# Hybrid layer: SSM and mLSTM token mixer followed by mixture-of-experts

A Trainium2 kernel in raw Bass, and a series of changes to it. Each change is traced through the code, then its result is given.

The kernel runs one hybrid block on 256 tokens as hand-written programs for sync, pool, scalar, vector and tensor, ordered against one another by named semaphores. Sync streams weight chunks through a six-slot ring. Tensor transposes `x` into PSUM, vector and scalar scale it into `xnT`, and tensor then forms 28 channel products that alternate between `B[6]` and `B[7]`, while vector and scalar finish the convolution and the gates. State-space and LSTM heads follow, their outputs are normalised and projected back into `x`, and a router picks four of 32 experts per token. Expert results accumulate in `B[0]` to `B[3]` before the final norm and the store.

## The inputs

The reference program's inputs, by name, type and shape:

~~~text
x: float32 [1, 256, 1024]
norm_mix_w: float32 [1, 1024]
w_in: float32 [1, 1024, 6688]
conv_w: float32 [1, 4, 1536]
conv_b: float32 [1, 1536]
dt_bias: float32 [1, 16]
a_log: float32 [1, 16]
d_skip: float32 [1, 16]
ssm_norm_w: float32 [1, 1024]
lstm_i_bias: float32 [1, 8]
lstm_f_bias: float32 [1, 8]
lstm_norm_w: float32 [1, 1024]
w_out: float32 [1, 2048, 1024]
norm_ffn_w: float32 [1, 1024]
w_router: float32 [1, 1024, 32]
b_router: float32 [1, 32]
w_gate_up: float32 [1, 32, 1024, 2048]
b_gate_up: float32 [1, 32, 2048]
w_down: float32 [1, 32, 1024, 1024]
b_down: float32 [1, 32, 1024]
norm_final_w: float32 [1024]
~~~

## The kernel

This version passes the check below. Parts that the changes do not touch are left out, as marked.

~~~python
import concourse.bass as bass
from concourse import mybir
from contextlib import ExitStack
P = 128
D = 1024
T = 256
TT = T // P
KT = D // P
H_SSM, HD_SSM = 16, 64
H_LSTM, HD_LSTM = 8, 128
W_SSM = H_SSM * HD_SSM
CONV_DIM = 1536
CONV_W = 4
NCH = CONV_DIM // P
XT_TILES = W_SSM // P
IN_DIM = 6688
COL_Z, COL_XBC, COL_DT = 0, 1024, 2560
COL_Q, COL_K, COL_V, COL_O, COL_I = 2576, 3600, 4624, 5648, 6672
NE = 32
TOPK = 4
FF = 1024
LIMIT, ALPHA = 7.0, 1.702
EPS = 1e-6
SL = 64
NBLK = T // SL
NV = NE * NBLK
MAXOVER = 16
SLOTS = 6
SLOTW = 4096
CW = SLOTW // KT
IN_COLS = ([COL_XBC + CW * i for i in range(3)] + [c + CW * i for c in (COL_Q, COL_K, COL_V, COL_Z, COL_O)
                                                   for i in range(2)])
NQK = NCH + 2 * H_LSTM
N_IN = len(IN_COLS)
I_GT, I_XS, I_CB = NCH + 3, NCH + 4, NCH + 6
N_OUT = 4
N_MIX = N_IN + N_OUT
CPE = 6
RSQRT_D = 1.0 / D
QK_SCALE = float(HD_LSTM) ** -0.5
BIG = 1e30
def hybrid_block(nc, x_d, norm_mix_w, w_in, conv_w, conv_b, dt_bias, a_log, d_skip, ssm_norm_w,
                 lstm_i_bias, lstm_f_bias, lstm_norm_w, w_out, norm_ffn_w, w_router, b_router,
                 w_gate_up, b_gate_up, w_down, b_down, norm_final_w, out_d):
    f32, bf16, i32, u32 = mybir.dt.float32, mybir.dt.bfloat16, mybir.dt.int32, mybir.dt.uint32
    ALU, ACT, AX = mybir.AluOpType, mybir.ActivationFunctionType, mybir.AxisListType
    V, S, G, E = nc.vector, nc.scalar, nc.gpsimd, nc.tensor
    ctx = ExitStack()
    with ctx:
        def sb(name, shape, dt=f32):
            return ctx.enter_context(nc.sbuf_tensor(name, shape, dt))
        def sem(name):
            return ctx.enter_context(nc.semaphore(name))
# ... lines 54 to 69 left out
        VW = HD_LSTM + 1
# ... lines 71 to 74 left out
        raw = sb("raw", [P, 3, CONV_W - 1 + T])
        csig = sb("csig", [P, 2, T])
        cbm = sb("cbm", [P, 2, 3 * P])
        dec = sb("dec", [P, 3, 3 * P])
        au = sb("au", [P, 2, 4, TT, P])
        auf = au[:, :, :, :, :].rearrange("p a b c d -> p (a b c d)")
        scr = auf.rearrange("p (t d) -> p t d", t=TT)
        small = sb("small", [P, KT, 32])
        wr = sb("wr", [P, KT, NE])
        NVEC = CONV_W * NCH + NCH + 3 * KT
        vecs = sb("vecs", [NVEC, P])
        vecT = sb("vecT", [P, NVEC])
        OFF_CB = CONV_W * NCH
        OFF_SN, OFF_LN, OFF_FN = (OFF_CB + NCH + KT * i for i in range(3))
        nfw = vecT[:, OFF_FN:OFF_FN + KT]
        nmr = sb("nmr", [KT, P])
        nmw = sb("nmw", [P, KT])
        dtb = sb("dtb", [P, H_SSM])
        alog = sb("alog", [P, H_SSM])
        dsk = sb("dsk", [P, H_SSM])
        br = sb("br", [P, NE])
        ifb = sb("ifb", [H_LSTM, 2])
        ident = sb("ident", [P, P])
        identb = sb("identb", [P, P], bf16)
        negm = sb("negm", [P, P], bf16)
# ... lines 100 to 107 left out
        ipart = sb("ipart", [P, 1])
        vmod = sb("vmod", [P, 1])
        thr = sb("thr", [P, 1])
        epst = sb("epst", [P, 1])
        st = sb("st", [P, 32])
        XS, YS, HS, FS = 0, 6, 12, 18
        junk = csig[:, :, :].rearrange("p a (b d) -> p a b d", b=2)
        ls = sb("ls", [P, 6, TT, H_LSTM])
        rb = sb("rb", [P, T])
        dsp = sb("dsp", [P, 7, 32])
        fsp = qT[:, :, :].rearrange("p a b -> p (a b)")[0:H_LSTM, 0:7 * T].rearrange("h (r t) -> h r t", r=7)
        dtt = sb("dtt", [P, TT, H_SSM])
        at = sb("at", [P, TT, H_SSM])
        r0 = sb("r0", [P, H_SSM])
        gates = kT[:, :, :].rearrange("p a b -> p (a b)")[0:H_LSTM, 0:7 * T].rearrange("h (r t) -> h r t", r=7)
        negG = sb("negG", [H_LSTM, T])
        agT = sb("agT", [P, 2, TT, H_LSTM])
        XT = convf[:, 0:512]
# ... lines 126 to 147 left out
        tabf = sb("tabf", [1, 2 * MAXOVER + 1])
        tab = sb("tab", [1, 2 * MAXOVER + 1], i32)
        B = [ctx.enter_context(nc.psum_tensor(f"bank{i}", [P, 512], f32)) for i in range(8)]
        ybank = [[B[0], B[1]], [B[2], B[3]]]
        hg, hu, outb, xb = B[4], B[5], B[6], B[7]
        s_x = [sem(f"x_loaded{t}") for t in range(TT)]
        s_nm, s_small, s_vec, s_par = sem("norm_mix_loaded"), sem("small_loaded"), sem("vecs_loaded"), sem("params_loaded")
        s_bias, s_wfin, s_out = sem("biases_loaded"), sem("final_weight_loaded"), sem("output_stored")
        full = [sem(f"slot_full{i}") for i in range(SLOTS)]
        used = sem("chunks_used")
        c_pool, c_eps, c_id, c_consts = sem("pool_chain"), sem("eps_ready"), sem("ident_ready"), sem("consts_ready")
        s_rms, s_rx, s_xT, s_xnv, s_xna, s_rbp, s_rb = (sem(n) for n in (
            "x_rms", "x_rstd", "xT_psum", "xnT_by_dve", "xnT_by_act", "rstd_row_psum", "rstd_row"))
        s_nmp, s_nmw, s_vps, s_vecT = sem("norm_mix_psum"), sem("norm_mix_ready"), sem("vecs_psum"), sem("vecT_ready")
        s_sml, s_spin, s_spln, s_expa, s_at, s_gh, s_em, s_gtp, s_gte, s_au = (sem(n) for n in (
            "small_projected", "softplus_in", "softplus_ln", "exp_a_log", "a_ready", "gates_by_head",
            "exp_neg_m", "gates_psum", "gates_by_token", "au_ready"))
        s_pj, s_pe, s_pa, s_raw, s_cv, s_cs, s_cd = (sem(n) for n in (
            "proj_psum", "proj_evicted_by_dve", "proj_evicted_by_act", "raw_ready", "conv_sum", "conv_sigmoid",
            "conv_done"))
        s_xsp, s_xse, s_cbp, s_cbe, s_seg, s_dec, s_m, s_y, s_yev = (sem(n) for n in (
            "xs_psum", "xs_evicted", "cb_psum", "cb_evicted", "seg_psum", "ssd_decay", "ssd_weights",
            "ssd_y_psum", "ssd_y_evicted"))
# ... lines 171 to 185 left out
        def chain(engine, semaphore):
            count = [0]
            def link(ins):
                count[0] += 1
                ins.then_inc(semaphore, 1)
                engine.wait_ge(semaphore, count[0])
            return link
        def slot_of(g):
            return g % SLOTS
        def fills(g):
            return 16 * (g // SLOTS + 1)
        w_in_v = w_in[0].rearrange("(j p) n -> p j n", p=P)
        w_out_v = w_out[0].rearrange("(j p) n -> p j n", p=P)
        wgu_v = w_gate_up[0].rearrange("e (j p) n -> e p j n", p=P)
        wdn_v = w_down[0].rearrange("e (j p) n -> e p j n", p=P)
        block = ctx.enter_context(nc.Block())
        @block.sync
        def _(sp):
            sp.dma_start(nmr[:, :], norm_mix_w[0].rearrange("(c p) -> c p", p=P)).then_inc(s_nm, 16)
            for t in range(TT):
                sp.dma_start(x[:, t, :], x_d[0, t * P:(t + 1) * P, :]).then_inc(s_x[t], 16)
            def mixer_chunk_used(g):
                if g < 7:
                    sp.wait_ge(s_pj, 4 * (g + 1))
                elif g < N_IN:
                    sp.wait_ge(s_pj, 28 + 2 * (g - 6))
                else:
                    sp.wait_ge(*((used, 1), (s_opa, 1), (used, 2), (s_op, 2))[g - N_IN])
            for g in range(N_MIX):
                if g >= SLOTS:
                    mixer_chunk_used(g - SLOTS)
                if g < N_IN:
                    c = IN_COLS[g]
                    dst = ring[:, slot_of(g), :].rearrange("p (j n) -> p j n", j=KT)
                    sp.dma_start(dst, w_in_v[:, :, c:c + CW]).then_inc(full[slot_of(g)], 16)
                    if g == 0:
                        sp.dma_start(small[:, :, 0:16], w_in_v[:, :, COL_DT:COL_DT + 16]).then_inc(s_small, 16)
                        sp.dma_start(small[:, :, 16:32], w_in_v[:, :, COL_I:COL_I + 16]).then_inc(s_small, 16)
                else:
                    k = g - N_IN
                    dst = ring[:, slot_of(g), :].rearrange("p (j n) -> p j n", j=4)
                    sp.dma_start(dst, w_out_v[:, 4 * k:4 * k + 4, :]).then_inc(full[slot_of(g)], 16)
            def load_expert(m, e, first=False):
                for c in range(CPE):
                    s = (N_MIX + c) % SLOTS
                    if first:
                        mixer_chunk_used(N_MIX + c - SLOTS)
                    elif c == 3:
                        sp.wait_ge(s_gu, m)
                    elif c == 5:
                        sp.wait_ge(s_dn, m)
                    else:
                        sp.wait_ge(used, 4 * m + (-1, 0, 1, 0, 2)[c])
                    if c < 4:
                        src = wgu_v[bass.ds(e, 1), :, 2 * c:2 * c + 2, :].rearrange("e p j n -> (e p) j n")
                        dst = ring[:, s, :].rearrange("p (j n) -> p j n", j=2)
                        sp.dma_start(dst, src).then_inc(full[s], 16)
                    else:
                        src = wdn_v[bass.ds(e, 1), :, 4 * (c - 4):4 * (c - 4) + 4, :].rearrange("e p j n -> (e p) j n")
                        dst = ring[:, s, :].rearrange("p (j n) -> p j n", j=4)
                        sp.dma_start(dst, src).then_inc(full[s], 16)
            load_expert(0, 0, first=True)
            with sp.Fori(1, NE) as n:
                load_expert(n, n)
            sp.wait_ge(s_tab, 1)
            over = sp.value_load(tab[0:1, 2 * MAXOVER:2 * MAXOVER + 1], min_val=0, max_val=MAXOVER - 1)
            with sp.If(over > 0):
                with sp.Fori(0, over) as i:
                    e = sp.value_load(tab[0:1, bass.ds(i + MAXOVER, 1)], min_val=0, max_val=NE - 1)
                    load_expert(i + NE, e)
            sp.wait_ge(s_fin, 1)
            sp.dma_start(out_d[0, 0:P, :], fin[:, 0, :]).then_inc(s_out, 16)
            sp.wait_ge(s_fin, 2)
            sp.dma_start(out_d[0, P:T, :], fin[:, 1, :]).then_inc(s_out, 16)
            sp.wait_ge(s_out, 32)
        @block.gpsimd
        def _(pool):
            link = chain(pool, c_pool)
            G.memset(epst[:, :], EPS).then_inc(c_eps, 1)
            link(G.memset(ident[:, :], 0.0))
            G.affine_select(out=ident[:, :], in_=ident[:, :], compare_op=ALU.not_equal, fill=1.0, base=0,
                            pattern=[[-1, P]], channel_multiplier=1).then_inc(c_id, 1)
            for m, val in ((identb, 0.0), (negm, 0.0), (tri_le, 1.0), (tri_gt, 1.0), (tri_lt, 1.0), (selall, 0.0)):
                last = G.memset(m[:], val)
            link(last)
            G.memset(ones[:, :], 1.0)
            def diagonal(m, op, fill, channel, pattern, base=0):
                return G.affine_select(out=m, in_=m, compare_op=op, fill=fill, base=base, pattern=pattern,
                                       channel_multiplier=channel)
            diagonal(identb[:, :], ALU.not_equal, 1.0, 1, [[-1, P]])
            diagonal(negm[:, :], ALU.is_ge, -BIG, -1, [[1, P]])
            diagonal(tri_le[:, :], ALU.is_ge, 0.0, -1, [[1, P]])
            diagonal(tri_lt[:, :], ALU.is_gt, 0.0, -1, [[1, P]])
            diagonal(tri_gt[:, :], ALU.is_gt, 0.0, 1, [[-1, P]])
            diagonal(selall[:, :, :], ALU.not_equal, 1.0, 1, [[0, NBLK], [-1, NE]])
            G.memset(raw[:, :, 0:CONV_W - 1], 0.0)
            G.iota(islot[:, :, :], pattern=[[0, 2], [1, SL]], base=1, channel_multiplier=0,
                   allow_small_or_imprecise_dtypes=True)
            G.iota(ie[:, :], pattern=[[1, NE]], base=0, channel_multiplier=0, allow_small_or_imprecise_dtypes=True)
            link(G.iota(ipart[:, :], pattern=[[0, 1]], base=0, channel_multiplier=1,
                        allow_small_or_imprecise_dtypes=True))
            for b in range(NBLK):
                rows = slice(b * NE, (b + 1) * NE)
                link(G.memset(thr[rows, :], float(b * SL) if b else BIG))
                link(G.iota(vmod[rows, :], pattern=[[0, 1]], base=0, channel_multiplier=1,
                            allow_small_or_imprecise_dtypes=True))
            G.memset(v1[:, :, :, HD_LSTM:VW], 1.0).then_inc(c_consts, 1)
            pool.wait_ge(s_at, 1)
            for g in range(4):
                if g >= 2:
                    pool.wait_ge(s_seg, 4 * (g - 1))
                for t in range(TT):
                    G.tensor_tensor(au[:, g % 2, :, t, :],
                                    tri_gt[:, :].unsqueeze(1).broadcast_to([P, 4, P]),
                                    at[:, t, 4 * g:4 * g + 4].unsqueeze(2).broadcast_to([P, 4, P]),
                                    ALU.mult).then_inc(s_au, 1)
            pool.wait_ge(s_yg, 1)
            pool.wait_ge(s_num, H_LSTM)
            link(G.memset(biases, 0.0))
            pool.dma_start(biases[0:NE, 0:2 * FF], b_gate_up[0]).then_inc(s_bias, 16)
            pool.dma_start(biases[0:NE, 2 * FF:3 * FF], b_down[0]).then_inc(s_bias, 16)
            pool.wait_ge(s_op, 2)
            pool.dma_start(wfin, norm_final_w.unsqueeze(0).broadcast_to([P, D])).then_inc(s_wfin, 16)
        @block.scalar
        def _(ac):
            ac.dma_start(vecs[0:OFF_CB, :], conv_w[0].rearrange("w (c p) -> (w c) p", p=P)).then_inc(s_vec, 16)
            for off, rows, v in ((OFF_CB, NCH, conv_b), (OFF_SN, KT, ssm_norm_w), (OFF_LN, KT, lstm_norm_w),
                                 (OFF_FN, KT, norm_ffn_w)):
                ac.dma_start(vecs[off:off + rows, :], v[0].rearrange("(c p) -> c p", p=P)).then_inc(s_vec, 16)
            ac.dma_start(dtb[:, :], dt_bias.broadcast_to([P, H_SSM])).then_inc(s_par, 16)
            ac.dma_start(alog[:, :], a_log.broadcast_to([P, H_SSM])).then_inc(s_par, 16)
            ac.dma_start(dsk[:, :], d_skip.broadcast_to([P, H_SSM])).then_inc(s_par, 16)
            ac.dma_start(ifb[:, 0:1], lstm_i_bias.rearrange("a h -> h a")).then_inc(s_par, 16)
            ac.dma_start(ifb[:, 1:2], lstm_f_bias.rearrange("a h -> h a")).then_inc(s_par, 16)
            ac.dma_start(wr[:, :, :], w_router[0].rearrange("(j p) n -> p j n", p=P)).then_inc(s_par, 16)
            ac.dma_start(br[:, :], b_router.broadcast_to([P, NE])).then_inc(s_par, 16)
            link = chain(ac, c_act)
            def rms(dst, src):
                return S.activation(dst, src, ACT.Sqrt, scale=RSQRT_D, bias=epst[:, :])
            ac.wait_ge(c_eps, 1)
            ac.wait_ge(s_nmw, 1)
            for t in range(TT):
                ac.wait_ge(s_x[t], 16)
                link(S.activation(scr[:, t, :], x[:, t, :], ACT.Square, accum_out=st[:, XS + t:XS + t + 1]))
                ac.wait_ge(s_xT, 2 * t + 2)
                for j in range(4, KT):
                    S.activation(xnT[:, j, t * P:(t + 1) * P], B[2 * t + 1][:, (j - 4) * P:(j - 3) * P], ACT.Copy,
                                 scale=nmw[:, j:j + 1]).then_inc(s_xna, 1)
            rms(st[:, XS + 2:XS + 4], st[:, XS:XS + 2]).then_inc(s_rms, 1)
            def conv_sigmoid(c):
                ac.wait_ge(s_cv, c + 1)
                if c >= 2:
                    ac.wait_ge(s_cd, c - 1)
                S.activation(csig[:, c % 2, :], conv[:, c, :], ACT.Sigmoid).then_inc(s_cs, 1)
            for c in range(NCH):
                conv_sigmoid(c)
                if c == 4:
                    ac.wait_ge(s_par, 112)
                    S.activation(alog[:, :], alog[:, :], ACT.Exp).then_inc(s_expa, 1)
                    for i, sp_t in enumerate((dsp, fsp)):
# ... lines 346 to 348 left out
                if c == 7:
                    ac.wait_ge(s_gh, 1)
                    S.activation(gates[:, 6, :], gates[:, 4, :], ACT.Exp, scale=-1.0).then_inc(s_em, 1)
            ac.wait_ge(s_gte, 1)
            ac.wait_ge(s_rx, 1)
            def by_token_tile(n):
                half, t = (n % 4) // 2, n % 2
                bank = B[6 + n % 2]
                ac.wait_ge(s_pj, NQK + n + 1)
                if n < 4:
                    dst, bank = v1[:, t, 4 * half:4 * half + 4, 0:HD_LSTM], bank[:, :].rearrange("p (h d) -> p h d", h=4)
                else:
                    dst, bank = (z, og)[n // 4 - 1][:, t, half * 512:(half + 1) * 512], bank[:, :]
                S.activation(dst, bank, ACT.Copy, scale=st[:, XS + 4 + t:XS + 5 + t]).then_inc(s_pa, 1)
            for h in range(H_SSM):
                ac.wait_ge(s_seg, h + 1)
# ... lines 365 to 369 left out
                if h % 2:
                    by_token_tile(h // 2)
            ac.wait_ge(s_pa, 8)
            ac.wait_ge(s_seg, H_SSM)
            for t in range(TT):
                S.activation(scr[:, t, :], z[:, t, :], ACT.Sigmoid).then_inc(s_zs, 1)
            ac.wait_ge(s_y, H_SSM)
            for h in range(H_LSTM):
# ... lines 378 to 381 left out
                S.activation(dec[:, h % 3, 2 * P:3 * P], B[2 + h % 2][:, 2 * P:3 * P], ACT.Exp,
                             bias=agT[:, 0, 1, h:h + 1]).then_inc(s_ld, 1)
                if h % 2:
                    by_token_tile(8 + h // 2)
                    for hh in (h - 1, h):
                        ac.wait_ge(s_hl, hh + 1)
                        if hh >= 2:
                            ac.wait_ge(s_nsq, hh - 1)
                        for t in range(TT):
                            ins = S.activation(junk[:, hh % 2, t, :], hl[:, t, hh, :], ACT.Square,
                                               accum_out=ls[:, 1, t, hh:hh + 1])
                        ins.then_inc(s_nsq, 1)
                if h == 3:
                    ac.wait_ge(s_yg, 1)
                    for t in range(TT):
                        S.activation(scr[:, t, :], yssm[:, t, :], ACT.Square, accum_out=st[:, YS + t:YS + t + 1])
            def mixed(r):
                ac.wait_ge(s_mxp, r + 1)
                for jj in range(2):
                    c = 2 * r + jj
                    dst = mixA[:, c, :] if c < 8 else mixB[:, c - 8, :]
                    ins = S.activation(dst, B[4 + r % 2][:, jj * T:(jj + 1) * T], ACT.Copy,
                                       scale=vecT[:, OFF_SN + c:OFF_SN + c + 1])
                ins.then_inc(s_mxe, 1)
            mixed(0)
            mixed(1)
            ac.wait_ge(s_pa, 12)
            for t in range(TT):
                ins = S.activation(og[:, t, :], og[:, t, :], ACT.Sigmoid)
# ... lines 411 to 414 left out
            ac.wait_ge(s_lr, 1)
            S.activation(ls[:, 3, :, :], ls[:, 5, :, :], ACT.Sqrt, scale=1.0 / HD_LSTM, bias=epst[:, :]).then_inc(s_lm, 1)
            for r in range(4, 8):
                mixed(r)
            for t in range(TT):
                ac.wait_ge(s_h, t + 1)
                link(S.activation(scr[:, t, :], x[:, t, :], ACT.Square, accum_out=st[:, HS + t:HS + t + 1]))
                rms(st[:, HS + 2 + t:HS + 3 + t], st[:, HS + t:HS + t + 1]).then_inc(s_rm3, 1)
                ac.wait_ge(s_hTp, 2 * t + 2)
                for j in range(4, KT):
                    S.activation(hT[:, j, t * P:(t + 1) * P], B[5 + 2 * t][:, (j - 4) * P:(j - 3) * P], ACT.Copy,
                                 scale=nfw[:, j:j + 1]).then_inc(s_hTa, 1)
            for t in range(TT):
                ac.wait_ge(s_tp, t + 1)
                S.activation(sm[:, t, 0:4], top[:, t, 0:4], ACT.Exp, bias=sm[:, t, 4:5],
                             accum_out=sm[:, t, 5:6]).then_inc(s_se, 1)
            def expert(m):
                ac.wait_ge(s_g, m + 1)
                S.activation(sig, gmin, ACT.Sigmoid, scale=ALPHA).then_inc(s_sig, 1)
                ac.wait_ge(s_pt, m + 1)
                S.activation(PTg.rearrange("p t n -> p (t n)"), outb[:, 0:T], ACT.Copy).then_inc(s_ptg, 1)
                ac.wait_ge(s_atp, m + 1)
                S.activation(actT, hg[:, :], ACT.Copy).then_inc(s_aT, 1)
                ac.wait_ge(s_dn, m + 1)
                S.activation(outS, outb[:, :], ACT.Copy).then_inc(s_os, 1)
# ... lines 440 to 452 left out
                ins.then_inc(s_fsq, 1)
            ac.wait_ge(s_frm, 1)
            rms(st[:, FS + 6:FS + 8], st[:, FS + 4:FS + 6]).then_inc(s_fr, 1)
        @block.vector
        def _(ve):
            link = chain(ve, c_dve)
            ve.wait_ge(s_nmp, 1)
            V.tensor_copy(nmw[:, :], B[6][:, 0:KT]).then_inc(s_nmw, 1)
            ve.wait_ge(s_nmw, 1)
            def transposed(dst, bank, t, wgt, done):
                V.tensor_tensor(dst[:, 0:4, t * P:(t + 1) * P], bank[:, :].rearrange("p (j t) -> p j t", j=4),
                                wgt[:, 0:4].unsqueeze(2).broadcast_to([P, 4, P]), ALU.mult).then_inc(done, 1)
            for t in range(TT):
                ve.wait_ge(s_xT, 2 * t + 1)
                transposed(xnT, B[2 * t], t, nmw, s_xnv)
            ve.wait_ge(s_vps, 1)
            V.tensor_copy(vecT[:, :], B[4][:, 0:NVEC]).then_inc(s_vecT, 1)
            ve.wait_ge(s_vecT, 1)
            ve.wait_ge(s_rms, 1)
            V.reciprocal(st[:, XS + 4:XS + 6], st[:, XS + 2:XS + 4]).then_inc(s_rx, 1)
            ve.wait_ge(s_rbp, 1)
            V.tensor_copy(rb[:, :], B[5][:, T:2 * T]).then_inc(s_rb, 1)
            ve.wait_ge(s_rb, 1)
            ve.wait_ge(s_rx, 1)
            def softplus_inputs():
                ve.wait_ge(s_sml, 1)
                ve.wait_ge(s_par, 112)
                for t in range(TT):
                    V.scalar_tensor_tensor(dsp[:, 0, t * H_SSM:(t + 1) * H_SSM], B[5][:, t * H_SSM:(t + 1) * H_SSM],
# ... lines 482 to 501 left out
            def ssd_gates():
                V.tensor_copy(dtt[:, :, :].rearrange("p t h -> p (t h)"), dsp[:, 6, :])
                ve.wait_ge(s_expa, 1)
                V.scalar_tensor_tensor(at[:, :, :], dsp[:, 6, :].rearrange("p (t h) -> p t h", t=TT), -1.0,
                                       alog[:, :].unsqueeze(1).broadcast_to([P, TT, H_SSM]),
                                       ALU.mult, ALU.mult).then_inc(s_at, 1)
            def lstm_gates():
                V.memset(fsp[:, 5, :], -1.0)
                link(V.memset(fsp[:, 4, :], 1.0))
                link(V.tensor_tensor(fsp[:, 6, :], fsp[:, 6, :], fsp[:, 5, :], ALU.mult))
                link(V.tensor_tensor_scan(gates[:, 1, :], fsp[:, 4, :], fsp[:, 6, :], 0.0, ALU.mult, ALU.add))
                link(V.tensor_tensor(gates[:, 2, :], gates[:, 0, :], gates[:, 1, :], ALU.subtract))
                link(V.tensor_tensor_scan(gates[:, 3, :], gates[:, 2, :], gates[:, 2, :], 0.0, ALU.max, ALU.max))
                V.tensor_scalar(negG[:, :], gates[:, 3, :], -1.0, None, ALU.mult)
                V.tensor_tensor(gates[:, 4, :], gates[:, 1, :], gates[:, 3, :], ALU.add).then_inc(s_gh, 1)
            def conv_finish(c):
                ve.wait_ge(s_cs, c + 1)
                V.tensor_tensor(conv[:, c, :], conv[:, c, :], csig[:, c % 2, :], ALU.mult).then_inc(s_cd, 1)
            ve.wait_ge(c_consts, 1)
            for c in range(NCH):
                ve.wait_ge(s_pj, c + 1)
                if c >= 3:
                    ve.wait_ge(s_cv, c - 2)
                V.tensor_tensor(raw[:, c % 3, CONV_W - 1:], B[6 + c % 2][:, 0:T], rb[:, :], ALU.mult).then_inc(s_pe, 1)
                ve.wait_ge(s_pe, c + 1)
                def tap(w):
                    return raw[:, c % 3, w:w + T], vecT[:, w * NCH + c:w * NCH + c + 1]
# ... lines 529 to 546 left out
            conv_finish(NCH - 1)
            def gates_by_token():
                ve.wait_ge(s_gtp, 1)
                V.tensor_copy(agT[:, :, :, :].rearrange("p a t h -> p (a t h)"), B[5][:, 80:112])
                V.tensor_copy(r0[:, :], B[5][:, 64:80]).then_inc(s_gte, 1)
            def xs_by_token(b):
                t, half = b // 2, b % 2
                ve.wait_ge(s_xsp, b + 1)
                src = B[b][:, :].rearrange("p (h d) -> p h d", h=8)
                for dst, wgt in ((xd, dtt[:, t, 8 * half:8 * half + 8]), (yssm, dsk[:, 8 * half:8 * half + 8])):
                    ins = V.tensor_tensor(dst[:, t, half * 512:(half + 1) * 512].rearrange("p (h d) -> p h d", h=8),
                                          src, wgt.unsqueeze(2).broadcast_to([P, 8, HD_SSM]), ALU.mult)
                ins.then_inc(s_xse, 1)
            def cb_masked(g):
                ve.wait_ge(s_cbp, g + 1)
                V.tensor_tensor(cbm[:, g, 0:2 * P].rearrange("p (b n) -> p b n", b=2),
                                B[4 + g][:, 0:2 * P].rearrange("p (b n) -> p b n", b=2),
                                tri_le[:, :].unsqueeze(1).broadcast_to([P, 2, P]), ALU.mult)
                V.tensor_copy(cbm[:, g, 2 * P:3 * P], B[4 + g][:, 2 * P:3 * P]).then_inc(s_cbe, 1)
            for i in range(NCH, NQK):
                h = i - NCH
                ve.wait_ge(s_pj, i + 1)
                dst = qT[:, h, :] if h < H_LSTM else kT[:, h - H_LSTM, :]
                V.tensor_tensor(dst, B[6 + i % 2][:, 0:T], rb[:, :], ALU.mult).then_inc(s_pe, 1)
                if i == I_GT:
                    gates_by_token()
                if i == I_XS:
                    for b in range(4):
                        xs_by_token(b)
                if i == I_CB:
                    cb_masked(0)
                    cb_masked(1)
# ... lines 579 to 589 left out
            def weights(h):
                ve.wait_ge(s_sp, h + 1)
                ve.wait_ge(s_ld, h + 1)
                V.scalar_tensor_tensor(dec[:, h % 3, :], B[h % 2][:, 0:3 * P], QK_SCALE, dec[:, h % 3, :],
                                       ALU.mult, ALU.mult).then_inc(s_sc, 1)
            for h in range(0, H_LSTM, 2):
# ... lines 596 to 604 left out
                for hh in (h, h + 1):
                    ve.wait_ge(s_num, hh + 1)
                    nb = B[4 + hh % 2][:, :].rearrange("p (t n) -> p t n", t=TT)
                    V.tensor_copy(hl[:, :, hh, :], nb[:, :, 0:HD_LSTM])
                    V.tensor_copy(ls[:, 0, :, hh:hh + 1], nb[:, :, HD_LSTM:HD_LSTM + 1]).then_inc(s_hl, 1)
            ve.wait_ge(s_hl, H_LSTM)
            ve.wait_ge(s_nsq, H_LSTM)
            link(V.scalar_tensor_tensor(ls[:, 5, :, :], ls[:, 0, :, :], -1.0, ls[:, 0, :, :], ALU.mult, ALU.max))
            link(V.tensor_tensor(ls[:, 5, :, :], ls[:, 5, :, :], agT[:, 1, :, :], ALU.max))
# ... lines 614 to 634 left out
            def choose(t):
                ve.wait_ge(s_op, t + 1)
                ve.wait_ge(s_ha, t + 1)
                for half in range(2):
                    part = x[:, t, half * 512:(half + 1) * 512]
                    ins = V.tensor_tensor(part, B[2 * t + half][:, :], part, ALU.add)
                ins.then_inc(s_h, 1)
                ve.wait_ge(s_hTp, 2 * t + 1)
                transposed(hT, B[4 + 2 * t], t, nfw, s_hTv)
                ve.wait_ge(s_rm3, t + 1)
                link(V.reciprocal(st[:, HS + 4 + t:HS + 5 + t], st[:, HS + 2 + t:HS + 3 + t]))
                ve.wait_ge(s_lgp, t + 1)
                V.scalar_tensor_tensor(lg[:, t, :], B[2 * t][:, 0:NE], st[:, HS + 4 + t:HS + 5 + t], br[:, :],
                                       ALU.mult, ALU.add).then_inc(s_lge, 1)
                ve.wait_ge(s_lge, t + 1)
# ... lines 650 to 657 left out
            def position_tables():
                ve.wait_ge(s_pos, 1)
                link(V.scalar_tensor_tensor(posm[:, :, 0:NE], xb[:, 64:64 + TT * NE].rearrange("p (t e) -> p t e", t=TT),
                                            1.0, mall[:, :, 0:NE], ALU.add, ALU.mult))
# ... lines 662 to 679 left out
            def pick(v):
                for t in range(TT):
                    ins = V.tensor_scalar(Pm[:, t, :], islot[:, 0, :], posm[:, t, bass.ds(v, 1)],
                                          st[:, HS + 4 + t:HS + 5 + t], ALU.is_equal, ALU.mult)
                ins.then_inc(s_P, 1)
            def pick_gated(v):
                for t in range(TT):
                    V.tensor_scalar(Pg[:, t, :], islot[:, :, :].rearrange("p a s -> p (a s)"), posm[:, t, bass.ds(v, 1)],
                                    gall[:, t, bass.ds(v, 1)], ALU.is_equal, ALU.mult)
                V.tensor_copy(sel, selall[:, :, :].rearrange("p b e -> p (b e)")[:, bass.ds(v, 1)]
                              .broadcast_to([P, SL])).then_inc(s_Pg, 1)
            def gathered():
                V.tensor_tensor(XT.rearrange("p (j s) -> p j s", j=KT), xb[:, :].rearrange("p (j s) -> p j s", j=KT),
                                nfw[:, :].unsqueeze(2).broadcast_to([P, KT, SL]), ALU.mult).then_inc(s_XT, 1)
            def swiglu(m):
                ve.wait_ge(s_gu, m + 1)
                V.tensor_scalar(gmin, hg[:, :], LIMIT, None, ALU.min).then_inc(s_g, 1)
                V.tensor_scalar(ucl, hu[:, :], -LIMIT, LIMIT, ALU.max, ALU.min).then_inc(s_u, 1)
                ve.wait_ge(s_sig, m + 1)
                V.tensor_tensor(gsg, gmin, sig, ALU.mult).then_inc(s_gs, 1)
                ve.wait_ge(s_gs, m + 1)
                V.scalar_tensor_tensor(act, ucl, 1.0, gsg, ALU.add, ALU.mult).then_inc(s_act, 1)
# ... lines 702 to 716 left out
            def main_item(n):
                swiglu(n)
                ve.wait_ge(s_xg, n + 2)
                gathered()
                pick(n + 2)
                ve.wait_ge(s_dnb, n + 1)
                pick_gated(n + 1)
# ... lines 724 to 747 left out
                                                 ALU.mult, ALU.mult)
                ins.then_inc(s_fin, 1)
        @block.tensor
        def _(pe):
            mm = E.matmul
            pe.wait_ge(c_id, 1)
            pe.wait_ge(s_nm, 16)
            E.transpose(B[6][:, 0:KT], nmr[:, :], ident[0:KT, 0:KT]).then_inc(s_nmp, 1)
            def transpose_x(t, banks, done):
                for j in range(KT):
                    ins = E.transpose(banks[2 * t + j // 4][:, (j % 4) * P:(j % 4 + 1) * P],
                                      x[:, t, j * P:(j + 1) * P], ident[:, :])
                    if j % 4 == 3:
                        ins.then_inc(done, 1)
            for t in range(TT):
                pe.wait_ge(s_x[t], 16)
                transpose_x(t, B[0:4], s_xT)
            pe.wait_ge(s_vec, 80)
            E.transpose(B[4][:, 0:NVEC], vecs[:, :], ident[0:NVEC, 0:NVEC]).then_inc(s_vps, 1)
            pe.wait_ge(s_xnv, 2)
            pe.wait_ge(s_xna, 8)
            def rstd_row():
                pe.wait_ge(s_rx, 1)
                for t in range(TT):
                    ins = mm(B[5][:, T + t * P:T + (t + 1) * P], st[:, XS + 4 + t:XS + 5 + t].broadcast_to([P, P]),
                             ident[:, :], start=True, stop=True)
                ins.then_inc(s_rbp, 1)
            def small_projections():
                pe.wait_ge(s_small, 32)
                pe.wait_ge(s_rb, 1)
                for t in range(TT):
                    for j in range(KT):
                        mm(B[5][:, t * 16:(t + 1) * 16], xnT[:, j, t * P:(t + 1) * P], small[:, j, 0:16],
                           start=j == 0, stop=j == KT - 1)
                pe.wait_ge(s_vecT, 1)
                for k in range(2):
                    for j in range(KT):
                        ins = mm(B[4][0:H_LSTM, k * T:(k + 1) * T], small[:, j, 16 + 8 * k:24 + 8 * k], xnT[:, j, :],
                                 start=j == 0, stop=j == KT - 1)
                ins.then_inc(s_sml, 1)
            def bank_free(i):
                if NQK <= i - 2:
                    pe.wait_ge(s_pa, i - 1 - NQK)
                elif i >= 2:
                    pe.wait_ge(s_pe, i - 1)
# ... lines 793 to 801 left out
            def by_token(i, g, t):
                bank = B[6 + i % 2]
                if t == 0:
                    pe.wait_ge(full[slot_of(g)], fills(g))
                bank_free(i)
                for j in range(KT):
                    ins = mm(bank[:, :], xnT[:, j, t * P:(t + 1) * P], ring[:, slot_of(g), j * CW:(j + 1) * CW],
                             start=j == 0, stop=j == KT - 1)
                ins.then_inc(s_pj, 1)
            for i in range(NCH):
                by_channel(i, i // 4, i % 4)
                if i == 0:
                    rstd_row()
                if i == 3:
                    small_projections()
            def gates_by_token():
                pe.wait_ge(s_at, 1)
                pe.wait_ge(s_em, 1)
                pe.wait_ge(c_consts, 1)
                mm(B[5][:, 64:80], tri_gt[:, :], at[:, 0, :], start=True, stop=True)
                for a, row in ((0, 2), (1, 6)):
                    for t in range(TT):
                        ins = E.transpose(B[5][:, 80 + 16 * a + 8 * t:88 + 16 * a + 8 * t],
                                          gates[:, row, t * P:(t + 1) * P], ident[0:H_LSTM, 0:H_LSTM])
                ins.then_inc(s_gtp, 1)
            def xs_by_token():
                pe.wait_ge(s_cd, XT_TILES)
                for t in range(TT):
                    for c in range(XT_TILES):
                        ins = E.transpose(B[2 * t + c // 4][:, (c % 4) * P:(c % 4 + 1) * P],
                                          conv[:, c, t * P:(t + 1) * P], ident[:, :])
                        if c % 4 == 3:
                            ins.then_inc(s_xsp, 1)
            def c_dot_b():
                pe.wait_ge(s_cd, NCH)
                pe.wait_ge(s_gte, 1)
                for g in range(2):
                    bT, cT = conv[:, XT_TILES + g, :], conv[:, XT_TILES + 2 + g, :]
                    mm(B[4 + g][:, 0:P], bT[:, 0:P], cT[:, 0:P], start=True, stop=True)
                    mm(B[4 + g][:, 2 * P:3 * P], bT[:, 0:P], cT[:, P:T], start=True, stop=True)
                    mm(B[4 + g][:, P:2 * P], bT[:, P:T], cT[:, P:T], start=True, stop=True).then_inc(s_cbp, 1)
            for i in range(NCH, NQK):
                if i == I_GT:
                    gates_by_token()
                if i == I_XS:
                    xs_by_token()
                if i == I_CB:
                    c_dot_b()
                by_channel(i, i // 4, i % 4)
            pe.wait_ge(s_xse, 4)
# ... lines 852 to 892 left out
            def lstm_product(h):
                pe.wait_ge(s_sc, h + 1)
                if h < 2:
                    pe.wait_ge(s_pa, 4)
                else:
                    pe.wait_ge(s_hl, h - 1)
# ... lines 899 to 908 left out
            def router_logits(t):
                pe.wait_ge(s_hTv, t + 1)
                pe.wait_ge(s_hTa, 4 * t + 4)
                for j in range(KT):
                    ins = mm(B[2 * t][:, 0:NE], hT[:, j, t * P:(t + 1) * P], wr[:, j, :],
                             start=j == 0, stop=j == KT - 1)
                ins.then_inc(s_lgp, 1)
            def mix_transposes(r):
                if r < 2:
                    pe.wait_ge(s_hl, H_LSTM)
                else:
                    pe.wait_ge(s_mxe, r - 1)
                for jj in range(2):
                    c = 2 * r + jj
                    for t in range(TT):
                        src = yssm[:, t, c * P:(c + 1) * P] if c < 8 else hl[:, t, c - 8, :]
                        ins = E.transpose(B[4 + r % 2][:, jj * T + t * P:jj * T + (t + 1) * P], src, ident[:, :])
                ins.then_inc(s_mxp, 1)
            def out_product(c, t):
# ... lines 928 to 937 left out
            for c in range(8):
# ... lines 939 to 941 left out
                if c == 0:
                    pe.wait_ge(s_sc, H_LSTM)
                for t in range(TT):
                    ins = out_product(c, t)
# ... lines 946 to 950 left out
            for t in range(TT):
                pe.wait_ge(s_ha, t + 1)
                for c in range(8, 16):
                    if t == 0 and c % 2 == 0:
                        pe.wait_ge(s_mxe, c // 2 + 1)
                    ins = out_product(c, t)
                    if t == TT - 1 and c == 11:
                        ins.then_inc(used, 1)
                    if t == TT - 1 and c == 12:
                        pe.wait_ge(s_h, 1)
                        transpose_x(0, B[4:8], s_hTp)
                    if t == TT - 1 and c == 14:
                        router_logits(0)
                ins.then_inc(s_op, 1)
            pe.wait_ge(s_h, 2)
            pe.wait_ge(s_pa, 12)
            transpose_x(1, B[4:8], s_hTp)
            router_logits(1)
            for t in range(TT):
                pe.wait_ge(s_lge, t + 1)
                for half in range(2):
                    mm(ybank[t][half][:, :], ident[:, :], x[:, t, half * 512:(half + 1) * 512], start=True, stop=False)
            pe.wait_ge(s_M, 2)
            mm(xb[:, 64:96], tri_lt[:, :], mall[:, 0, 0:NE], start=True, stop=True)
            mm(xb[:, 96:128], ones[:, :], mall[:, 0, 0:NE], start=True, stop=False)
            mm(xb[:, 96:128], tri_lt[:, :], mall[:, 1, 0:NE], start=False, stop=True).then_inc(s_pos, 1)
            def gather(p):
                pe.wait_ge(s_P, p)
                for j in range(KT):
                    for t in range(TT):
                        ins = mm(xb[:, j * SL:(j + 1) * SL], x[:, t, j * P:(j + 1) * P], Pm[:, t, :], start=t == 0, stop=t == TT - 1)
                ins.then_inc(s_xg, 1)
            def column_tiles(bank, lhsT, rhs, start, stop):
                for hf in range(2):
                    ins = mm(bank[hf * SL:(hf + 1) * SL, :], lhsT[hf], rhs[hf], start=start, stop=stop)
                return ins
# ... lines 987 to 1002 left out
            def transpose_gates():
                for t in range(TT):
                    ins = E.transpose(outb[:, t * P:(t + 1) * P], Pg[:, t, :], ident[:, :])
                ins.then_inc(s_pt, 1)
# ... lines 1007 to 1026 left out
            def scatter(m, last=False, again=False):
                pe.wait_ge(s_os, m + 1)
                for t in range(TT):
                    for hf in range(2):
                        rows = slice(hf * SL, (hf + 1) * SL)
                        ins = mm(ybank[t][hf][:, :], PTg[rows, t, :], outS[rows, :], start=False, stop=last,
                                 skip_group_check=again)
                ins.then_inc(s_sca, 1)
# ... lines 1035 to 1067 left out
_INS = ['x', 'norm_mix_w', 'w_in', 'conv_w', 'conv_b', 'dt_bias', 'a_log', 'd_skip', 'ssm_norm_w', 'lstm_i_bias',
        'lstm_f_bias', 'lstm_norm_w', 'w_out', 'norm_ffn_w', 'w_router', 'b_router', 'w_gate_up', 'b_gate_up',
        'w_down', 'b_down', 'norm_final_w']
def kernel(**inputs):
# ... lines 1072 to 1077 left out
    for name in _INS:
        a = _np.ascontiguousarray(inputs[name])
        arrays[f"in_{name}_dram"] = a
        args.append(nc.dram_tensor(f"in_{name}_dram", a.shape, _mybir.dt.from_np(a.dtype), kind="ExternalInput").ap())
    args.append(nc.dram_tensor("out_0_dram", (1, T, D), _mybir.dt.float32, kind="ExternalOutput").ap())
# ... lines 1083 to 1086 left out
~~~

## The check

Each version is built for the chip and then run in the instruction-level simulator with its race detector on. The run must end, and the outputs must be finite and agree with the reference within bounds. A version can fail by a data race (a PSUM bank conflict among them), a semaphore race, a deadlock, NaN or inf, wrong values, a read of memory that it has not written, or a refusal by the build. The simulator fills memory that was never written with NaN and refuses most reads of bytes that still belong to an earlier tile.

## Change 1, to the kernel above

~~~diff
--- before.py
+++ after.py
@@ -465,9 +465,6 @@
             for t in range(TT):
                 ve.wait_ge(s_xT, 2 * t + 1)
                 transposed(xnT, B[2 * t], t, nmw, s_xnv)
-            ve.wait_ge(s_vps, 1)
-            V.tensor_copy(vecT[:, :], B[4][:, 0:NVEC]).then_inc(s_vecT, 1)
-            ve.wait_ge(s_vecT, 1)
             ve.wait_ge(s_rms, 1)
             V.reciprocal(st[:, XS + 4:XS + 6], st[:, XS + 2:XS + 4]).then_inc(s_rx, 1)
             ve.wait_ge(s_rbp, 1)
@@ -568,7 +565,7 @@
                 ve.wait_ge(s_pj, i + 1)
                 dst = qT[:, h, :] if h < H_LSTM else kT[:, h - H_LSTM, :]
                 V.tensor_tensor(dst, B[6 + i % 2][:, 0:T], rb[:, :], ALU.mult).then_inc(s_pe, 1)
-                if i == I_GT:
+                if i == NCH:
                     gates_by_token()
                 if i == I_XS:
                     for b in range(4):
~~~

The change deletes vector's wait on `s_vps`, its copy of `B[4]` into `vecT` and the `s_vecT` signal, and moves vector's `gates_by_token` call from `I_GT` to `NCH`. Two things are to be checked: whether tensor can raise `s_gtp` at `I_GT` while vector waits for it at `NCH`, and whether `vecT` is written and `s_vecT` raised before every reader and waiter needs them.

Vector at `i == NCH`, which is 12, raises `s_pe` to 13 with its product and then waits for `s_gtp`. Tensor must pass products 12, 13 and 14 to reach its own call at `I_GT`, which is 15, and `bank_free(14)` asks for `s_pe` at `i - 1`, or 13. That count is already there, so the earlier wait on vector holds no bank that tensor needs.

`vecT` was filled by `V.tensor_copy(vecT[:, :], B[4][:, 0:NVEC])`, which also carried the increment of `s_vecT`. Tensor still transposes `vecs` into `B[4]`, but the result no longer goes to SBUF. Vector passes `s_rms`, `s_rbp` and `c_consts`, takes product 0 at `s_pj` 1 and fills `raw`. `tap(w)` then gives the convolution `vecT[:, w * NCH + c:w * NCH + c + 1]`, columns that hold nothing written.

A second fault is that tensor's `pe.wait_ge(s_vecT, 1)` in `small_projections` can never pass. Tensor arrives there only after product 3, while the taps of `c = 0` need product 0, so the unwritten read comes first.

Verdict: it reads memory that it has not written, or goes out of bounds.

Result: the version read memory that it had not written, or went out of bounds.

~~~text
RuntimeError: Attempt to read data for sbuf tensor vecT (id: 23) accessed memory that's uninitialized
~~~

## Change 2, to the kernel above

~~~diff
--- before.py
+++ after.py
@@ -814,16 +814,15 @@
                     rstd_row()
                 if i == 3:
                     small_projections()
-            def gates_by_token():
-                pe.wait_ge(s_at, 1)
-                pe.wait_ge(s_em, 1)
-                pe.wait_ge(c_consts, 1)
-                mm(B[5][:, 64:80], tri_gt[:, :], at[:, 0, :], start=True, stop=True)
-                for a, row in ((0, 2), (1, 6)):
-                    for t in range(TT):
-                        ins = E.transpose(B[5][:, 80 + 16 * a + 8 * t:88 + 16 * a + 8 * t],
-                                          gates[:, row, t * P:(t + 1) * P], ident[0:H_LSTM, 0:H_LSTM])
-                ins.then_inc(s_gtp, 1)
+            pe.wait_ge(s_at, 1)
+            pe.wait_ge(s_em, 1)
+            pe.wait_ge(c_consts, 1)
+            mm(B[5][:, 64:80], tri_gt[:, :], at[:, 0, :], start=True, stop=True)
+            for a, row in ((0, 2), (1, 6)):
+                for t in range(TT):
+                    ins = E.transpose(B[5][:, 80 + 16 * a + 8 * t:88 + 16 * a + 8 * t],
+                                      gates[:, row, t * P:(t + 1) * P], ident[0:H_LSTM, 0:H_LSTM])
+            ins.then_inc(s_gtp, 1)
             def xs_by_token():
                 pe.wait_ge(s_cd, XT_TILES)
                 for t in range(TT):
@@ -841,8 +840,6 @@
                     mm(B[4 + g][:, 2 * P:3 * P], bT[:, 0:P], cT[:, P:T], start=True, stop=True)
                     mm(B[4 + g][:, P:2 * P], bT[:, P:T], cT[:, P:T], start=True, stop=True).then_inc(s_cbp, 1)
             for i in range(NCH, NQK):
-                if i == I_GT:
-                    gates_by_token()
                 if i == I_XS:
                     xs_by_token()
                 if i == I_CB:
~~~

The change inlines tensor's `gates_by_token` ahead of the loop from `NCH` to `NQK`, instead of calling it at `I_GT`. Two things are to be checked: whether `s_at`, `s_em` and `c_consts` can all be raised with only the first `NCH` channel products issued by tensor, and whether `B[5][:, 64:112]` stays free of conflicting accesses from that earlier write until vector's copies raise `s_gte`.

Scalar raises `s_em` at `c == 7`, ahead of `conv_sigmoid(8)`. Vector's `conv_finish(NCH - 1)` needs `s_cs` at 12, so `s_em` is up before vector's loop from `NCH` begins. `s_at` comes from `ssd_gates`, fed by `s_expa` from scalar's `c == 4` and by the projections tensor makes at `i == 3`. Vector's call at `I_GT` already depends on `s_at` through `s_gtp`, and iterations 12 to 14 ahead of it do one `tensor_tensor` each. Pool raises `c_consts` before it waits on any other engine. Twelve products therefore suffice.

In `B[5]`, `rb` was copied from columns 256:512 before `s_rb`, and columns 0:32 were read by `softplus_inputs`, which feeds `s_at`. The new writes fill 64:112 after both. Vector then reads channel products from `B[6 + i % 2]`, `xs_by_token` writes `B[0]` to `B[3]`, and `c_dot_b` waits for `s_gte` before it writes `B[5]`. The values stay intact until vector, at 15, finds `s_gtp` at 1 and copies them. `kT`, which shares bytes with `gates`, is first overwritten at `i` = 20, behind that wait.

Verdict: it passes the check.

Result: the version passed the check.

## Change 3, on top of change 2

~~~diff
--- before.py
+++ after.py
@@ -32,7 +32,7 @@
                                                    for i in range(2)])
 NQK = NCH + 2 * H_LSTM
 N_IN = len(IN_COLS)
-I_GT, I_XS, I_CB = NCH + 3, NCH + 4, NCH + 6
+I_XS, I_CB = NCH + 4, NCH + 6
 N_OUT = 4
 N_MIX = N_IN + N_OUT
 CPE = 6
@@ -81,14 +81,12 @@
         scr = auf.rearrange("p (t d) -> p t d", t=TT)
         small = sb("small", [P, KT, 32])
         wr = sb("wr", [P, KT, NE])
-        NVEC = CONV_W * NCH + NCH + 3 * KT
+        NVEC = CONV_W * NCH + NCH + 4 * KT
         vecs = sb("vecs", [NVEC, P])
         vecT = sb("vecT", [P, NVEC])
         OFF_CB = CONV_W * NCH
-        OFF_SN, OFF_LN, OFF_FN = (OFF_CB + NCH + KT * i for i in range(3))
-        nfw = vecT[:, OFF_FN:OFF_FN + KT]
-        nmr = sb("nmr", [KT, P])
-        nmw = sb("nmw", [P, KT])
+        OFF_SN, OFF_LN, OFF_MN, OFF_FN = (OFF_CB + NCH + KT * i for i in range(4))
+        nmw, nfw = vecT[:, OFF_MN:OFF_MN + KT], vecT[:, OFF_FN:OFF_FN + KT]
         dtb = sb("dtb", [P, H_SSM])
         alog = sb("alog", [P, H_SSM])
         dsk = sb("dsk", [P, H_SSM])
@@ -201,7 +199,6 @@
         block = ctx.enter_context(nc.Block())
         @block.sync
         def _(sp):
-            sp.dma_start(nmr[:, :], norm_mix_w[0].rearrange("(c p) -> c p", p=P)).then_inc(s_nm, 16)
             for t in range(TT):
                 sp.dma_start(x[:, t, :], x_d[0, t * P:(t + 1) * P, :]).then_inc(s_x[t], 16)
             def mixer_chunk_used(g):
@@ -310,7 +307,7 @@
         def _(ac):
             ac.dma_start(vecs[0:OFF_CB, :], conv_w[0].rearrange("w (c p) -> (w c) p", p=P)).then_inc(s_vec, 16)
             for off, rows, v in ((OFF_CB, NCH, conv_b), (OFF_SN, KT, ssm_norm_w), (OFF_LN, KT, lstm_norm_w),
-                                 (OFF_FN, KT, norm_ffn_w)):
+                                 (OFF_MN, KT, norm_mix_w), (OFF_FN, KT, norm_ffn_w)):
                 ac.dma_start(vecs[off:off + rows, :], v[0].rearrange("(c p) -> c p", p=P)).then_inc(s_vec, 16)
             ac.dma_start(dtb[:, :], dt_bias.broadcast_to([P, H_SSM])).then_inc(s_par, 16)
             ac.dma_start(alog[:, :], a_log.broadcast_to([P, H_SSM])).then_inc(s_par, 16)
@@ -323,7 +320,7 @@
             def rms(dst, src):
                 return S.activation(dst, src, ACT.Sqrt, scale=RSQRT_D, bias=epst[:, :])
             ac.wait_ge(c_eps, 1)
-            ac.wait_ge(s_nmw, 1)
+            ac.wait_ge(s_vecT, 1)
             for t in range(TT):
                 ac.wait_ge(s_x[t], 16)
                 link(S.activation(scr[:, t, :], x[:, t, :], ACT.Square, accum_out=st[:, XS + t:XS + t + 1]))
@@ -456,18 +453,15 @@
         @block.vector
         def _(ve):
             link = chain(ve, c_dve)
-            ve.wait_ge(s_nmp, 1)
-            V.tensor_copy(nmw[:, :], B[6][:, 0:KT]).then_inc(s_nmw, 1)
-            ve.wait_ge(s_nmw, 1)
+            ve.wait_ge(s_vps, 1)
+            V.tensor_copy(vecT[:, :], B[4][:, 0:NVEC]).then_inc(s_vecT, 1)
+            ve.wait_ge(s_vecT, 1)
             def transposed(dst, bank, t, wgt, done):
                 V.tensor_tensor(dst[:, 0:4, t * P:(t + 1) * P], bank[:, :].rearrange("p (j t) -> p j t", j=4),
                                 wgt[:, 0:4].unsqueeze(2).broadcast_to([P, 4, P]), ALU.mult).then_inc(done, 1)
             for t in range(TT):
                 ve.wait_ge(s_xT, 2 * t + 1)
                 transposed(xnT, B[2 * t], t, nmw, s_xnv)
-            ve.wait_ge(s_vps, 1)
-            V.tensor_copy(vecT[:, :], B[4][:, 0:NVEC]).then_inc(s_vecT, 1)
-            ve.wait_ge(s_vecT, 1)
             ve.wait_ge(s_rms, 1)
             V.reciprocal(st[:, XS + 4:XS + 6], st[:, XS + 2:XS + 4]).then_inc(s_rx, 1)
             ve.wait_ge(s_rbp, 1)
@@ -568,7 +562,7 @@
                 ve.wait_ge(s_pj, i + 1)
                 dst = qT[:, h, :] if h < H_LSTM else kT[:, h - H_LSTM, :]
                 V.tensor_tensor(dst, B[6 + i % 2][:, 0:T], rb[:, :], ALU.mult).then_inc(s_pe, 1)
-                if i == I_GT:
+                if i == NCH:
                     gates_by_token()
                 if i == I_XS:
                     for b in range(4):
@@ -751,8 +745,8 @@
         def _(pe):
             mm = E.matmul
             pe.wait_ge(c_id, 1)
-            pe.wait_ge(s_nm, 16)
-            E.transpose(B[6][:, 0:KT], nmr[:, :], ident[0:KT, 0:KT]).then_inc(s_nmp, 1)
+            pe.wait_ge(s_vec, 96)
+            E.transpose(B[4][:, 0:NVEC], vecs[:, :], ident[0:NVEC, 0:NVEC]).then_inc(s_vps, 1)
             def transpose_x(t, banks, done):
                 for j in range(KT):
                     ins = E.transpose(banks[2 * t + j // 4][:, (j % 4) * P:(j % 4 + 1) * P],
@@ -762,8 +756,6 @@
             for t in range(TT):
                 pe.wait_ge(s_x[t], 16)
                 transpose_x(t, B[0:4], s_xT)
-            pe.wait_ge(s_vec, 80)
-            E.transpose(B[4][:, 0:NVEC], vecs[:, :], ident[0:NVEC, 0:NVEC]).then_inc(s_vps, 1)
             pe.wait_ge(s_xnv, 2)
             pe.wait_ge(s_xna, 8)
             def rstd_row():
~~~

The change loads `norm_mix_w` into `vecs`, makes `nmw` a slice of `vecT`, moves the `vecs` transpose and copy first, and has vector call `gates_by_token` at `NCH`. Two things are to be checked: whether `s_vec` at 96 covers every row of `vecs` at the offsets its readers use, and whether `s_vecT` can be raised before, and orders, every use of `nmw` and reuse of `B[4]`.

Scalar starts six loads on `s_vec`: 48 rows of `conv_w`, 12 of `conv_b` at 48, and 8 rows each at `OFF_SN` 60, `OFF_LN` 68, `OFF_MN` 76 and `OFF_FN` 84. The rows sum to 92, the new `NVEC`. Six loads post 16 each, so 96 stands only when every one has landed, which is what the Trainium skill's page "DMA: Bandwidth & Descriptors" says a full count means. `mixed` reads `OFF_SN + c` up to `c` = 15, and 60 and 68 are still adjacent, so columns 60 to 75 are its two weights.

Scalar issues those loads before `ac.wait_ge(s_vecT, 1)`. Tensor waits only for `c_id` and `s_vec` before the transpose, and vector's first instruction is the copy, so `s_vecT` depends on nothing that uses `nmw`. Vector waits for it before `transposed`, and scalar before its copies scaled by `nmw[:, j:j + 1]`. `transpose_x` writes `B[0:4]`, and `small_projections` writes `B[4]` behind `pe.wait_ge(s_vecT, 1)`. At `NCH` vector finds `s_gtp` raised, since tensor does that before product 12.

Verdict: it passes the check.

Result: the version passed the check.

## Change 4, on top of change 3

~~~diff
--- before.py
+++ after.py
@@ -109,7 +109,7 @@
         epst = sb("epst", [P, 1])
         st = sb("st", [P, 32])
         XS, YS, HS, FS = 0, 6, 12, 18
-        junk = csig[:, :, :].rearrange("p a (b d) -> p a b d", b=2)
+        junk = sb("junk", [P, HD_LSTM])
         ls = sb("ls", [P, 6, TT, H_LSTM])
         rb = sb("rb", [P, T])
         dsp = sb("dsp", [P, 7, 32])
@@ -149,14 +149,14 @@
         ybank = [[B[0], B[1]], [B[2], B[3]]]
         hg, hu, outb, xb = B[4], B[5], B[6], B[7]
         s_x = [sem(f"x_loaded{t}") for t in range(TT)]
-        s_nm, s_small, s_vec, s_par = sem("norm_mix_loaded"), sem("small_loaded"), sem("vecs_loaded"), sem("params_loaded")
+        s_small, s_vec, s_par = sem("small_loaded"), sem("vecs_loaded"), sem("params_loaded")
         s_bias, s_wfin, s_out = sem("biases_loaded"), sem("final_weight_loaded"), sem("output_stored")
         full = [sem(f"slot_full{i}") for i in range(SLOTS)]
         used = sem("chunks_used")
         c_pool, c_eps, c_id, c_consts = sem("pool_chain"), sem("eps_ready"), sem("ident_ready"), sem("consts_ready")
         s_rms, s_rx, s_xT, s_xnv, s_xna, s_rbp, s_rb = (sem(n) for n in (
             "x_rms", "x_rstd", "xT_psum", "xnT_by_dve", "xnT_by_act", "rstd_row_psum", "rstd_row"))
-        s_nmp, s_nmw, s_vps, s_vecT = sem("norm_mix_psum"), sem("norm_mix_ready"), sem("vecs_psum"), sem("vecT_ready")
+        s_vps, s_vecT = sem("vecs_psum"), sem("vecT_ready")
         s_sml, s_spin, s_spln, s_expa, s_at, s_gh, s_em, s_gtp, s_gte, s_au = (sem(n) for n in (
             "small_projected", "softplus_in", "softplus_ln", "exp_a_log", "a_ready", "gates_by_head",
             "exp_neg_m", "gates_psum", "gates_by_token", "au_ready"))
@@ -382,10 +382,8 @@
                     by_token_tile(8 + h // 2)
                     for hh in (h - 1, h):
                         ac.wait_ge(s_hl, hh + 1)
-                        if hh >= 2:
-                            ac.wait_ge(s_nsq, hh - 1)
                         for t in range(TT):
-                            ins = S.activation(junk[:, hh % 2, t, :], hl[:, t, hh, :], ACT.Square,
+                            ins = S.activation(junk[:, :], hl[:, t, hh, :], ACT.Square,
                                                accum_out=ls[:, 1, t, hh:hh + 1])
                         ins.then_inc(s_nsq, 1)
                 if h == 3:
~~~

The change gives `junk` its own one-row-block buffer in place of the four regions of `csig`, removes scalar's `s_nsq` wait before the squares, and drops three semaphores. Two things are to be checked: whether scalar's successive writes of the same `junk` bytes are ordered, and whether vector's wait on `s_nsq` for `H_LSTM` still covers every sum in `ls[:, 1]`.

`junk` is now 128 columns, and every square of `hl` writes all of `junk[:, :]`. For each `hh` scalar waits for `s_hl` at `hh + 1`, then issues the squares for `t = 0` and `t = 1` with no wait between them. In the version it starts from, `hh % 2` and `t` chose one of four regions, and a region came round two heads later behind `s_nsq` at `hh - 1`. Here the first repeat is immediate: at `h` = 1, `hh` = 0, the `t = 1` square writes the bytes of the `t = 0` square, and no semaphore stands between the two writes. The race detector refuses that pair. The sums themselves do not overlap, since each goes to its own `ls[:, 1, t, hh:hh + 1]`, and no printed line reads `junk`.

`s_nsq` receives one increment per head, on the `t = 1` square, so 8 against `ve.wait_ge(s_nsq, H_LSTM)` with `H_LSTM` = 8. The removed wait was on scalar's side and neither added nor consumed counts, so this place holds. The unordered writes of `junk` decide.

Verdict: it fails with a data race.

Result: the version failed with a data race.

~~~text
RaceCondition: Single-core race (core 0)
WRITE(junk) without proper synchronization with prior op WRITE(junk) which is Activation instruction #90, but this WRITE is only synchronized with Activation instructions through #88.
Prior Instruction I-476 : ACT Activation wait:S[hl_ready]>=1 out=[dt.float32@junk_set:[[128, 128], [1, 128]], dt.float32@ls_set+16:[[96, 128], [1, 1]]] in=[dt.float32@conv_set:[[3072, 128], [1, 128]], 0, 1, 0] func=ActivationFunctionType.Square 
Current Instruction I-477 : ACT Activation out=[dt.float32@junk_set:[[128, 128], [1, 128]], dt.float32@ls_set+24:[[96, 128], [1, 1]]] in=[dt.float32@conv_set+1024:[[3072, 128], [1, 128]], 0, 1, 0] func=ActivationFunctionType.Square  update:S[num_squares]++1
~~~

## Change 5, to the kernel above

~~~diff
--- before.py
+++ after.py
@@ -456,18 +456,15 @@
         @block.vector
         def _(ve):
             link = chain(ve, c_dve)
-            ve.wait_ge(s_nmp, 1)
-            V.tensor_copy(nmw[:, :], B[6][:, 0:KT]).then_inc(s_nmw, 1)
-            ve.wait_ge(s_nmw, 1)
+            ve.wait_ge(s_vps, 1)
+            V.tensor_copy(vecT[:, :], B[4][:, 0:NVEC]).then_inc(s_vecT, 1)
+            ve.wait_ge(s_vecT, 1)
             def transposed(dst, bank, t, wgt, done):
                 V.tensor_tensor(dst[:, 0:4, t * P:(t + 1) * P], bank[:, :].rearrange("p (j t) -> p j t", j=4),
                                 wgt[:, 0:4].unsqueeze(2).broadcast_to([P, 4, P]), ALU.mult).then_inc(done, 1)
             for t in range(TT):
                 ve.wait_ge(s_xT, 2 * t + 1)
                 transposed(xnT, B[2 * t], t, nmw, s_xnv)
-            ve.wait_ge(s_vps, 1)
-            V.tensor_copy(vecT[:, :], B[4][:, 0:NVEC]).then_inc(s_vecT, 1)
-            ve.wait_ge(s_vecT, 1)
             ve.wait_ge(s_rms, 1)
             V.reciprocal(st[:, XS + 4:XS + 6], st[:, XS + 2:XS + 4]).then_inc(s_rx, 1)
             ve.wait_ge(s_rbp, 1)
~~~

The change moves vector's copy of `B[4]` into `vecT` ahead of the `transposed` calls, in place of its copy of `B[6]` into `nmw` and the `s_nmw` signal. Two things are to be checked: whether tensor can reach the transpose that raises `s_vps` without waiting on `s_xnv`, and whether `nmw` is written and `s_nmw` raised before scalar and vector depend on them.

Tensor waits for `c_id` and `s_nm`, transposes `nmr` into `B[6]`, and runs `transpose_x` for both tiles behind `s_x[t]`. It then waits for `s_vec` at 80, which scalar's five loads supply, and raises `s_vps`. Its wait `pe.wait_ge(s_xnv, 2)` comes after that. Vector can therefore take `s_vps`, copy `B[4]` into `vecT` and pass its own `s_vecT` wait; the moved copy closes no circle.

`nmw` is a separate `[P, KT]` buffer, and the deleted `V.tensor_copy(nmw[:, :], B[6][:, 0:KT])` filled it. The transposed weights now stay in `B[6]`. Vector's next wait, `s_xT` at 1, is met once four tiles of `x` are in `B[0]`, and `transposed(xnT, B[2 * t], t, nmw, s_xnv)` multiplies by `wgt[:, 0:4]`, four columns of `nmw` that were never written.

The deleted line also raised `s_nmw`, so scalar stays at `ac.wait_ge(s_nmw, 1)` and tensor later lacks `s_xna` at 8. From scalar, vector's path to `transposed` needs only the loads issued before that wait, so the unwritten read is reached regardless.

Verdict: it reads memory that it has not written, or goes out of bounds.

Result: the version read memory that it had not written, or went out of bounds.

~~~text
RuntimeError: Attempt to read data for sbuf tensor nmw (id: 25) accessed memory that's uninitialized
~~~
